# Earlier prefetch of the second layer's parameters, and its first modulation expansions interleaved with the previous residual normalisation

A Trainium2 kernel in raw Bass, reviewed for correctness before it was run.

## The reference

~~~python
import math
import jax, jax.numpy as jnp
from jax import lax
import numpy as np
D_MODEL = 1024
BATCH = 1
SEQ = 128
DEPTH = 2
DEC_BATCH = 1
DEC_SEQ = 256
PAST_LEN = 128
GRID_W = 64
HEAD_DIM = 64
DIFF_HEADS = 4
GQA_HEADS = 8
GQA_KV_HEADS = 2
GQA_GROUP = GQA_HEADS // GQA_KV_HEADS
DIFF_WIDTH = DIFF_HEADS * 2 * HEAD_DIM
GQA_WIDTH = GQA_HEADS * HEAD_DIM
KV_WIDTH = GQA_KV_HEADS * HEAD_DIM
MIX_WIDTH = DIFF_WIDTH + GQA_WIDTH
IN_COLS = 3 * DIFF_WIDTH + GQA_WIDTH + 2 * KV_WIDTH
IN_SPLITS = (DIFF_WIDTH, 2 * DIFF_WIDTH, 3 * DIFF_WIDTH,
             3 * DIFF_WIDTH + GQA_WIDTH, 3 * DIFF_WIDTH + GQA_WIDTH + KV_WIDTH)
D_FF = 2816
N_EXPERTS = 8
TOP_K = 2
N_DENSE = (DEPTH + 1) // 2
N_MOE = DEPTH // 2
Q_BLOCK = 128
ROPE_THETA = 10000.0
EPS = 1e-6
DEEPNORM_ALPHA = (2 * DEPTH) ** 0.25
DEEPNORM_BETA = (8 * DEPTH) ** -0.25
kernel_name = "hybrid_diffusion_diffattn_gqa_moe_step"
def layer_norm(x, g, b):
    xf = x.astype(jnp.float32)
    mu = jnp.mean(xf, axis=-1, keepdims=True)
    var = jnp.mean(jnp.square(xf - mu), axis=-1, keepdims=True)
    return ((xf - mu) * lax.rsqrt(var + EPS)).astype(x.dtype) * g + b
def rms_norm(x, g):
    xf = x.astype(jnp.float32)
    return (xf * lax.rsqrt(jnp.mean(xf * xf, axis=-1, keepdims=True) + EPS)).astype(x.dtype) * g
def axial_rope_tables(n_tokens, dtype):
    rows = n_tokens // GRID_W
    row = jnp.repeat(jnp.arange(rows, dtype=jnp.float32), GRID_W)
    col = jnp.tile(jnp.arange(GRID_W, dtype=jnp.float32), rows)
    n_freq = HEAD_DIM // 4
    inv = ROPE_THETA ** (-jnp.arange(n_freq, dtype=jnp.float32) / n_freq)
    ar = row[:, None] * inv
    ac = col[:, None] * inv
    ang = jnp.concatenate([ar, ar, ac, ac], axis=-1)
    return jnp.cos(ang).astype(dtype), jnp.sin(ang).astype(dtype)
def apply_axial_rope(x, cos, sin):
    x1, x2, x3, x4 = jnp.split(x, 4, axis=-1)
    rot = jnp.concatenate([-x2, x1, -x4, x3], axis=-1)
    shape = (1, cos.shape[0]) + (1,) * (x.ndim - 3) + (HEAD_DIM,)
    return x * cos.reshape(shape) + rot * sin.reshape(shape)
def sweep_query_blocks(fn, q):
    b, n = q.shape[:2]
    nb = n // Q_BLOCK
    blocks = jnp.moveaxis(q.reshape((b, nb, Q_BLOCK) + q.shape[2:]), 1, 0)
    out = lax.map(fn, blocks)
    return jnp.moveaxis(out, 0, 1).reshape((b, n) + out.shape[3:])
def diff_lambda_value(lp, lam_init):
    lpf = lp.astype(jnp.float32)
    return jnp.exp(jnp.sum(lpf[0] * lpf[1])) - jnp.exp(jnp.sum(lpf[2] * lpf[3])) + lam_init
def diff_attention(q, k, v, lam):
    scale = HEAD_DIM ** -0.5
    def block(qb):
        s = jnp.einsum('bqhcd,bkhcd->bchqk', qb, k).astype(jnp.float32) * scale
        p = jax.nn.softmax(s, axis=-1)
        a = p[:, 0] - lam * p[:, 1]
        return jnp.einsum('bhqk,bkhe->bqhe', a.astype(v.dtype), v)
    return sweep_query_blocks(block, q)
def gqa_attention(q, k, v):
    scale = HEAD_DIM ** -0.5
    def block(qb):
        b, nq = qb.shape[:2]
        qg = qb.reshape(b, nq, GQA_KV_HEADS, GQA_GROUP, HEAD_DIM)
        s = jnp.einsum('bqkgd,btkd->bkgqt', qg, k).astype(jnp.float32) * scale
        p = jax.nn.softmax(s, axis=-1).astype(v.dtype)
        o = jnp.einsum('bkgqt,btkd->bqkgd', p, v)
        return o.reshape(b, nq, GQA_HEADS, HEAD_DIM)
    return sweep_query_blocks(block, q)
def project_heads(h, w_in, qk_gain):
    b, n, _ = h.shape
    a_q, a_k, a_v, b_q, b_k, b_v = jnp.split(h @ w_in, list(IN_SPLITS), axis=-1)
    a_q = a_q.reshape(b, n, DIFF_HEADS, 2, HEAD_DIM)
    a_k = a_k.reshape(b, n, DIFF_HEADS, 2, HEAD_DIM)
    a_v = a_v.reshape(b, n, DIFF_HEADS, 2 * HEAD_DIM)
    b_q = rms_norm(b_q.reshape(b, n, GQA_HEADS, HEAD_DIM), qk_gain[0])
    b_k = rms_norm(b_k.reshape(b, n, GQA_KV_HEADS, HEAD_DIM), qk_gain[1])
    b_v = b_v.reshape(b, n, GQA_KV_HEADS, HEAD_DIM)
    return a_q, a_k, a_v, b_q, b_k, b_v
def mixer_output(a_q, a_k, a_v, b_q, b_k, b_v, lam, lam_init, subln_gain, w_out):
    o_a = rms_norm(diff_attention(a_q, a_k, a_v, lam), subln_gain) * (1.0 - lam_init)
    o_b = gqa_attention(b_q, b_k, b_v)
    b, n = o_a.shape[:2]
    o = jnp.concatenate([o_a.reshape(b, n, DIFF_WIDTH), o_b.reshape(b, n, GQA_WIDTH)], axis=-1)
    return o @ w_out
def ada_modulation(cond, w_ada, b_ada):
    m = jax.nn.silu(cond) @ w_ada + b_ada
    return jnp.split(m[..., None, :], 6, axis=-1)
def swiglu(h, wg, wu, wd):
    return (jax.nn.silu(h @ wg) * (h @ wu)) @ wd
def moe_swiglu(h, w_router, wg, wu, wd):
    logits = (h @ w_router).astype(jnp.float32)
    top_v, top_i = lax.top_k(logits, TOP_K)
    top_p = jax.nn.softmax(top_v, axis=-1)
    gates = jnp.sum(jax.nn.one_hot(top_i, N_EXPERTS, dtype=jnp.float32) * top_p[..., None], axis=-2)
    act = jax.nn.silu(jnp.einsum('bnd,edf->bnef', h, wg)) * jnp.einsum('bnd,edf->bnef', h, wu)
    act = act * gates.astype(h.dtype)[..., None]
    return jnp.einsum('bnef,efd->bnd', act, wd)
def channel_mixer(l, h, w_ffn_gate, w_ffn_up, w_ffn_down, w_router, w_moe_gate, w_moe_up, w_moe_down):
    if l % 2 == 0:
        i = l // 2
        return swiglu(h, w_ffn_gate[i], w_ffn_up[i], w_ffn_down[i])
    i = l // 2
    return moe_swiglu(h, w_router[i], w_moe_gate[i], w_moe_up[i], w_moe_down[i])
def setup_inputs(seed: int = 0) -> dict:
    key = jax.random.key(seed)
    ks = jax.random.split(key, 24)
    nrm = jax.random.normal
    f32 = jnp.float32
    col_scale = jnp.concatenate([
        jnp.ones((2 * DIFF_WIDTH,), f32), jnp.full((DIFF_WIDTH,), DEEPNORM_BETA, f32),
        jnp.ones((GQA_WIDTH + KV_WIDTH,), f32), jnp.full((KV_WIDTH,), DEEPNORM_BETA, f32)])
    return {
        "x_prompt": nrm(ks[0], (BATCH, SEQ, D_MODEL), f32),
        "x_sample": nrm(ks[1], (DEC_BATCH, DEC_SEQ, D_MODEL), f32),
        "cache_a_k": nrm(ks[2], (DEC_BATCH, DEPTH, PAST_LEN, DIFF_HEADS, 2, HEAD_DIM), f32),
        "cache_a_v": 0.5 * nrm(ks[3], (DEC_BATCH, DEPTH, PAST_LEN, DIFF_HEADS, 2 * HEAD_DIM), f32),
        "cache_b_k": nrm(ks[4], (DEC_BATCH, DEPTH, PAST_LEN, GQA_KV_HEADS, HEAD_DIM), f32),
        "cache_b_v": 0.5 * nrm(ks[5], (DEC_BATCH, DEPTH, PAST_LEN, GQA_KV_HEADS, HEAD_DIM), f32),
        "c": nrm(ks[6], (DEC_BATCH, D_MODEL), f32),
        "c_ctx": nrm(ks[7], (D_MODEL,), f32),
        "w_ada": nrm(ks[8], (DEPTH, D_MODEL, 6 * D_MODEL), f32) * D_MODEL ** -0.5,
        "b_ada": 0.01 * nrm(ks[9], (DEPTH, 6 * D_MODEL), f32),
        "w_in": nrm(ks[10], (DEPTH, D_MODEL, IN_COLS), f32) * D_MODEL ** -0.5 * col_scale,
        "w_out": nrm(ks[11], (DEPTH, MIX_WIDTH, D_MODEL), f32) * MIX_WIDTH ** -0.5 * DEEPNORM_BETA,
        "diff_lambda": 0.1 * nrm(ks[12], (DEPTH, 4, HEAD_DIM), f32),
        "diff_subln": 1.0 + 0.02 * nrm(ks[13], (DEPTH, 2 * HEAD_DIM), f32),
        "qk_norm_gain": 1.0 + 0.02 * nrm(ks[14], (DEPTH, 2, HEAD_DIM), f32),
        "ln_gain": 1.0 + 0.02 * nrm(ks[15], (DEPTH, 2, D_MODEL), f32),
        "ln_bias": 0.02 * nrm(ks[16], (DEPTH, 2, D_MODEL), f32),
        "w_ffn_gate": nrm(ks[17], (N_DENSE, D_MODEL, D_FF), f32) * D_MODEL ** -0.5,
        "w_ffn_up": nrm(ks[18], (N_DENSE, D_MODEL, D_FF), f32) * D_MODEL ** -0.5,
        "w_ffn_down": nrm(ks[19], (N_DENSE, D_FF, D_MODEL), f32) * D_FF ** -0.5 * DEEPNORM_BETA,
        "w_router": nrm(ks[20], (N_MOE, D_MODEL, N_EXPERTS), f32) * D_MODEL ** -0.5,
        "w_moe_gate": nrm(ks[21], (N_MOE, N_EXPERTS, D_MODEL, D_FF), f32) * D_MODEL ** -0.5,
        "w_moe_up": nrm(ks[22], (N_MOE, N_EXPERTS, D_MODEL, D_FF), f32) * D_MODEL ** -0.5,
        "w_moe_down": nrm(ks[23], (N_MOE, N_EXPERTS, D_FF, D_MODEL), f32) * D_FF ** -0.5 * DEEPNORM_BETA,
    }
def reference(x_prompt, x_sample, cache_a_k, cache_a_v, cache_b_k, cache_b_v, c, c_ctx,
              w_ada, b_ada, w_in, w_out, diff_lambda, diff_subln, qk_norm_gain, ln_gain, ln_bias,
              w_ffn_gate, w_ffn_up, w_ffn_down, w_router, w_moe_gate, w_moe_up, w_moe_down):
    rope_cos, rope_sin = axial_rope_tables(x_sample.shape[1], x_sample.dtype)
    xp, xs = x_prompt, x_sample
    ctx_a_k, ctx_a_v, ctx_b_k, ctx_b_v = [], [], [], []
    for l in range(DEPTH):
        lam_init = 0.8 - 0.6 * math.exp(-0.3 * l)
        lam = diff_lambda_value(diff_lambda[l], lam_init)
        p_sh1, p_sc1, p_g1, p_sh2, p_sc2, p_g2 = ada_modulation(c_ctx, w_ada[l], b_ada[l])
        s_sh1, s_sc1, s_g1, s_sh2, s_sc2, s_g2 = ada_modulation(c, w_ada[l], b_ada[l])
        hp = xp * (1 + p_sc1) + p_sh1
        a_q, a_k, a_v, b_q, b_k, b_v = project_heads(hp, w_in[l], qk_norm_gain[l])
        ctx_a_k.append(a_k)
        ctx_a_v.append(a_v)
        ctx_b_k.append(b_k)
        ctx_b_v.append(b_v)
        mix_p = mixer_output(a_q, a_k, a_v, b_q, b_k, b_v, lam, lam_init, diff_subln[l], w_out[l])
        xp = layer_norm(DEEPNORM_ALPHA * xp + p_g1 * mix_p, ln_gain[l, 0], ln_bias[l, 0])
        hs = xs * (1 + s_sc1) + s_sh1
        a_q, a_k, a_v, b_q, b_k, b_v = project_heads(hs, w_in[l], qk_norm_gain[l])
        a_q = apply_axial_rope(a_q, rope_cos, rope_sin)
        a_k = apply_axial_rope(a_k, rope_cos, rope_sin)
        b_q = apply_axial_rope(b_q, rope_cos, rope_sin)
        b_k = apply_axial_rope(b_k, rope_cos, rope_sin)
        a_k = jnp.concatenate([a_k, cache_a_k[:, l]], axis=1)
        a_v = jnp.concatenate([a_v, cache_a_v[:, l]], axis=1)
        b_k = jnp.concatenate([b_k, cache_b_k[:, l]], axis=1)
        b_v = jnp.concatenate([b_v, cache_b_v[:, l]], axis=1)
        mix_s = mixer_output(a_q, a_k, a_v, b_q, b_k, b_v, lam, lam_init, diff_subln[l], w_out[l])
        xs = layer_norm(DEEPNORM_ALPHA * xs + s_g1 * mix_s, ln_gain[l, 0], ln_bias[l, 0])
        hp = xp * (1 + p_sc2) + p_sh2
        ffn_p = channel_mixer(l, hp, w_ffn_gate, w_ffn_up, w_ffn_down,
                              w_router, w_moe_gate, w_moe_up, w_moe_down)
        xp = layer_norm(DEEPNORM_ALPHA * xp + p_g2 * ffn_p, ln_gain[l, 1], ln_bias[l, 1])
        hs = xs * (1 + s_sc2) + s_sh2
        ffn_s = channel_mixer(l, hs, w_ffn_gate, w_ffn_up, w_ffn_down,
                              w_router, w_moe_gate, w_moe_up, w_moe_down)
        xs = layer_norm(DEEPNORM_ALPHA * xs + s_g2 * ffn_s, ln_gain[l, 1], ln_bias[l, 1])
    new_cache_a_k = jnp.stack(ctx_a_k, axis=1)
    new_cache_a_v = jnp.stack(ctx_a_v, axis=1)
    new_cache_b_k = jnp.stack(ctx_b_k, axis=1)
    new_cache_b_v = jnp.stack(ctx_b_v, axis=1)
    return (xp, xs, new_cache_a_k, new_cache_a_v, new_cache_b_k, new_cache_b_v)
_drawn_inputs = setup_inputs
def setup_inputs(seed=0):
    import zlib
    import numpy as np
    out = dict(_drawn_inputs(seed))
    spreads = {}
    factors = {'cache_b_k': 6.212,
     'cache_b_v': 5.688,
     'b_ada': 3.907,
     'diff_lambda': 4.193,
     'diff_subln': 6.704,
     'qk_norm_gain': 2.697}
    for name, (base, spread) in spreads.items():
        noise = np.random.default_rng([zlib.crc32(name.encode()), seed]).standard_normal(out[name].shape)
        drawn = base * np.exp(spread * noise) if base else spread * noise
        out[name] = __import__('jax').numpy.asarray(drawn.astype(out[name].dtype))
    for name, factor in factors.items():
        out[name] = (out[name] * factor).astype(out[name].dtype)
    return out
~~~

## The kernel before

This version passed the check below.

Parts that the change does not touch are left out, as marked.

~~~python
import math
from contextlib import ExitStack
import numpy as np
import concourse.bass as bass
from concourse import mybir
F32 = mybir.dt.float32
F32R = mybir.dt.float32r
I32 = mybir.dt.int32
ALU = mybir.AluOpType
ACT = mybir.ActivationFunctionType
AX = mybir.AxisListType.X
P = 128
D = 1024
KD = D // P
DEPTH = 2
NT = 3
HD = 64
DH, GH, GKV = 4, 8, 2
DW = DH * 2 * HD
GW = GH * HD
KVW = GKV * HD
COLS = 3 * DW + GW + 2 * KVW
AQ, AK, AV, BQ, BK, BV = 0, DW, 2 * DW, 3 * DW, 3 * DW + GW, 3 * DW + GW + KVW
F = 2816
FC = 256
NCH = F // FC
NE = 8
GRID_W = 64
EPS = 1e-6
ALPHA = (2 * DEPTH) ** 0.25
SCALE = HD ** -0.5
TOKENS = NT * P
BT = 64
MAX_BLOCKS = TOKENS // BT
MAX_PAIRS = MAX_BLOCKS // 2
GU_SLOTS = 3
D_SLOTS = 3
GU_USES = [4, 4, 3]
UNITS = 24
NGROUPS = 14
POSTS = [(0, 1), (0, 2), (1, 1), (1, 2), (3, 0), (3, 1), (3, 2), (4, 0), (4, 1), (4, 2)]
GROUPS = [(0, 0), (0, 1), (0, 2), (1, 0), (1, 1), (1, 2), ("ca", 0), ("cb", 0),
          (3, 0), (3, 1), (3, 2), (4, 0), (4, 1), (4, 2)]
PIECE_COLS = [(0, 512), (512, 512), (1024, 512), (1536, 512), (2048, 256)]
C_ID, C_UP, C_ONES = 0, 128, 256
C_COS, C_SIN = 384, 512
C_SEL = 640
C_PIECE = 896
C_LOW = 920
C_IOTA = 984
C_END = C_IOTA + TOKENS
def shape_constants():
    c = np.zeros((P, C_END), np.float32)
    r = np.arange(P)
    c[:, C_ID:C_ID + P] = np.eye(P)
    c[:, C_UP:C_UP + P] = r[:, None] < r[None, :]
    c[:, C_IOTA:C_IOTA + TOKENS] = np.arange(TOKENS)
    c[:, C_ONES:C_ONES + P] = 1
    n_freq = HD // 4
    inv = np.float32(10000.0) ** (-np.arange(n_freq, dtype=np.float32) / n_freq)
    pos = np.arange(2 * P)
    ar = (pos // GRID_W).astype(np.float32)[:, None] * inv
    ac = (pos % GRID_W).astype(np.float32)[:, None] * inv
    ang = np.concatenate([ar, ar, ac, ac], axis=-1)
    sign = np.repeat(np.array([-1, 1, -1, 1], np.float32), n_freq)
# ... lines 66 to 71 left out
    e = np.arange(NE)
    c[:, C_LOW:C_LOW + 64] = (e[None, :] < e[:, None]).reshape(-1)
    return c
def tile_of_unit(v):
# ... lines 76 to 78 left out
PROJ_HALVES = 14
WEIGHT_PARTS = PROJ_HALVES + 3 * NCH
ACT_PARTS = 8 + 6 + 8
def ada_expands_before(j):
    return [0, 1, 2, 3, 4, 6, 8, 9, 10, 11, 12, 12][j]
def build(nc, x_prompt, x_sample, cache_a_k, cache_a_v, cache_b_k, cache_b_v, c, c_ctx, w_ada,
# ... lines 85 to 88 left out
    with ctx:
        def sb(name, shape, dt=F32):
            return ctx.enter_context(nc.sbuf_tensor(name, shape, dt))
        def sb_two(name, shape):
            with nc.sbuf_tensor(name, shape, F32) as values:
                pass
            return values, sb(name + "_parts", shape, F32R)
        def sem(name):
            return ctx.enter_context(nc.semaphore(name))
# ... lines 98 to 175 left out
        ps = ctx.enter_context(nc.psum_tensor("ps", [P, 8, 512], F32))
# ... lines 177 to 184 left out
        silu_done = sem("silu_done")
        ada_mm = sem("ada_mm")
        ada_row_copied = sem("ada_row_copied")
        ada_expanded = sem("ada_expanded")
        ada_exp_copied = sem("ada_exp_copied")
        x_ready = sem("x_ready")
        xT_mm = sem("xT_mm")
        hT_act = sem("hT_act")
# ... lines 193 to 223 left out
        proj_half_used = sem("proj_half_used")
        chunk_done = sem("chunk_done")
        router_loaded = sem("router_loaded")
        logit_mm = sem("logit_mm")
# ... lines 228 to 246 left out
        def ada_piece(l, j):
            src = w_ada[l].rearrange("(p k) n -> p k n", k=KD)[:, :, 512 * j:512 * j + 512]
            gu_plan.append((("w", src, 512), (ada_mm, 12 * l + j + 1)))
        DENSE = NT * NCH
        for l in range(DEPTH):
# ... lines 252 to 261 left out
            if l == 0:
                for ch in range(NCH):
                    gu_plan.append((("f", ch, 0), (gu_mm, NT * ch + NT)))
        n_static = len(gu_plan)
# ... lines 266 to 270 left out
        gu_static = list(used)
        first_gu = {0: 0, 1: 19 + NCH}
        dense_gu = 19
        def piece_view(k, w=512):
# ... lines 275 to 307 left out
        def _(sp):
            def load_chunk(slot, wg, wu, ch):
                for a, src in enumerate(gate_up_src(wg, wu, ch)):
                    sp.dma_start(chunk_view(slot)[:, :, a, :], src).then_inc(gu_landed[slot], 16)
            last_user = [None] * GU_SLOTS
            for k, ((kind, src, w), release) in enumerate(gu_plan):
                slot = gu_slot[k]
                if last_user[slot] is not None:
                    sp.wait_ge(*last_user[slot])
                last_user[slot] = release
# ... lines 318 to 321 left out
                else:
                    load_chunk(slot, w_ffn_gate[0], w_ffn_up[0], src)
                    for ch in ([] if src == 0 else [src - 1] if src < NCH - 1 else [src - 1, src]):
                        if ch == 0:
                            sp.wait_ge(out_mm, 6)
                        if ch >= D_SLOTS:
                            sp.wait_ge(chunk_done, ch - D_SLOTS + 1)
                        sp.dma_start(down_view(ch % D_SLOTS), down_src(w_ffn_down[0], ch)).then_inc(
                            d_landed[ch % D_SLOTS], 16)
            sp.wait_ge(out_mm, 12)
            with sp.Fori(0, NE) as t:
                for ch in range(NCH):
                    before = ch - 3 if ch >= 3 else [9, 10, 8][ch] - NCH
                    sp.wait_ge(chunk_done, t * NCH + (NCH + before + 1))
                    load_chunk(ch % GU_SLOTS, w_moe_gate[0, t], w_moe_up[0, t], ch)
                    sp.dma_start(down_view(ch % D_SLOTS), down_src(w_moe_down[0, t], ch)).then_inc(
                        d_landed[ch % D_SLOTS], 16)
        @block.gpsimd
        def _(pool):
            n_rstd = [0]
            def rstds(n, width):
                for _ in range(n):
                    n_rstd[0] += 1
                    pool.wait_ge(var_ready, n_rstd[0])
                    pool.tensor_tensor(rstd[:, 0:width], var_in[:, 0:width], neg_half[:, 0:width],
                                       ALU.pow).then_inc(rstd_ready, 1)
            def load_params(l):
                src = [(lam_in[:, :, :], diff_lambda[l].rearrange("a d -> (a d)").partition_broadcast(P)
                        .rearrange("p (a d) -> p a d", a=4)),
                       (subln[:, :], diff_subln[l].partition_broadcast(P)),
                       (qk_gain[:, :, :], qk_norm_gain[l].rearrange("a d -> (a d)").partition_broadcast(P)
                        .rearrange("p (a d) -> p a d", a=2)),
                       (bada[:, :], b_ada[l].rearrange("(j n) -> j n", n=512)),
                       (cache_a[:, 0, :], cache_a_k[0, l].rearrange("t h c d -> t (h c d)")),
                       (cache_a[:, 1, :], cache_a_v[0, l].rearrange("t h d -> t (h d)")),
                       (cache_b[:, 0, :], cache_b_k[0, l].rearrange("t h d -> t (h d)")),
                       (cache_b[:, 1, :], cache_b_v[0, l].rearrange("t h d -> t (h d)"))]
                for dst, s in src:
                    pool.dma_start(dst, s).then_inc(params_loaded, 16)
            def load_ln(l, which):
                pool.dma_start(ln_par[:, 0, :], ln_gain[l, which].partition_broadcast(P)).then_inc(ln_loaded, 16)
                pool.dma_start(ln_par[:, 1, :], ln_bias[l, which].partition_broadcast(P)).then_inc(ln_loaded, 16)
            pool.dma_start(cst[:, :], consts).then_inc(first_loaded, 16)
            pool.dma_start(cond_raw[:, 0, :], c_ctx.rearrange("(p k) -> p k", k=KD)).then_inc(first_loaded, 16)
            pool.dma_start(cond_raw[:, 1, :], c[0].rearrange("(p k) -> p k", k=KD)).then_inc(first_loaded, 16)
            pool.dma_start(x[:, 0, :], x_prompt[0]).then_inc(first_loaded, 16)
            pool.dma_start(x[:, 1:3, :], x_sample[0].rearrange("(i p) d -> p i d", p=P)).then_inc(first_loaded, 16)
            pool.dma_start(w_rt[:, :, :], w_router[0].rearrange("(k p) e -> p k e", p=P)).then_inc(router_loaded, 16)
            for l in range(DEPTH):
                if l:
                    pool.wait_ge(x_ready, 6)
                load_params(l)
                rstds(3, 8)
                rstds(3, 2)
                pool.wait_ge(post_done, 10 * l + 10)
                pool.wait_ge(qkv_copied, 15 * l + 15)
                pool.dma_start(new_a_k[0, l].rearrange("t h c d -> t (h c d)"), qkv[:, 0, AK:AV]).then_inc(stored, 16)
                pool.dma_start(new_a_v[0, l].rearrange("t h d -> t (h d)"), qkv[:, 0, AV:BQ]).then_inc(stored, 16)
                pool.dma_start(new_b_k[0, l].rearrange("t h d -> t (h d)"), qkv[:, 0, BK:BV]).then_inc(stored, 16)
                pool.dma_start(new_b_v[0, l].rearrange("t h d -> t (h d)"), qkv[:, 0, BV:COLS]).then_inc(stored, 16)
                rstds(3, 4)
                pool.wait_ge(oT_mm, 6 * l + 6)
                load_ln(l, 0)
                rstds(3, 1)
                pool.wait_ge(x_ready, 6 * l + 3)
                if l == 0:
                    pool.wait_ge(gu_mm, DENSE)
                load_ln(l, 1)
                rstds(3, 1)
            pool.wait_ge(x_ready, 12)
            pool.dma_start(y_prompt[0], x[:, 0, :]).then_inc(stored, 16)
            pool.dma_start(y_sample[0].rearrange("(i p) d -> p i d", p=P), x[:, 1:3, :]).then_inc(stored, 16)
            pool.wait_ge(stored, 16 * (4 * DEPTH + 2))
        @block.scalar
        def _(act):
            def copy_ada_row(l, j):
                a = 12 * l + j
                act.wait_ge(ada_mm, a + 1)
                if j >= 10:
                    dst = gate2_rows[:, j - 10, :]
                    if l:
                        act.wait_ge(ada_expanded, 16)
                else:
                    dst = ada_row[:, :]
                    if a:
                        act.wait_ge(ada_expanded, 16 * l + ada_expands_before(j))
                act.activation(dst, ps[0:2, 7, :], ACT.Copy).then_inc(ada_row_copied, 1)
            def split_proj_weight(l, h):
                g = PROJ_HALVES * l + h
                k, value, _, hi = proj_half(l, h)
                act.wait_ge(gu_landed[gu_slot[k]], gu_value[k])
                if g >= 3:
                    lb, hb = divmod(g - 3, PROJ_HALVES)
                    if hb % 2 == 0:
                        act.wait_ge(proj_half_used, PROJ_HALVES // 2 * lb + hb // 2 + 1)
                    elif hb < 10:
# ... lines 418 to 421 left out
            def split_ffn_weight(q):
# ... lines 423 to 429 left out
                else:
                    act.wait_ge(d_landed[ch % D_SLOTS], 16 * (ch // D_SLOTS + 1))
                    if ch >= 2:
                        act.wait_ge(chunk_done, ch - 1)
                act.activation(hi, value, ACT.Copy).then_inc(weight_hi, 1)
            def modulate(l, which):
                h = 2 * l + which
                hi = None if l and which else ffn_in_hi if which else proj_in_hi
                for kc in range(KD):
                    if kc % 2:
                        if hi is not None:
                            act.wait_ge(hT_dve, 4 * h + kc // 2 + 1)
                            act.activation(hi[:, kc, :], hT[:, kc, :], ACT.Copy).then_inc(input_hi, 1)
                        continue
                    act.wait_ge(xT_mm, 8 * h + kc + 1)
                    act.wait_ge(ada_exp_copied, 16 * l + (16 if which else 4))
                    b = 4 + kc % 2
                    act.activation(hT[:, kc, 0:P], ps[:, b, 0:P], ACT.Identity,
                                   bias=mod[:, 2 * which, kc, 0:1], scale=mod[:, 2 * which + 1, kc, 0:1])
                    act.activation(hT[:, kc, P:TOKENS], ps[:, b, P:TOKENS], ACT.Identity,
                                   bias=mod[:, 2 * which, kc, 1:2],
                                   scale=mod[:, 2 * which + 1, kc, 1:2]).then_inc(hT_act, 1)
                    if hi is not None:
                        act.wait_ge(hT_act, 4 * h + kc // 2 + 1)
                        act.activation(hi[:, kc, :], hT[:, kc, :], ACT.Copy).then_inc(input_hi, 1)
# ... lines 455 to 585 left out
            with act.Fori(0, NE) as t:
                nb = act.value_load(sched[0:1, bass.ds(t, 1)], min_val=1, max_val=MAX_BLOCKS)
                b0 = act.value_load(sched[0:1, bass.ds(t + (NE + 1), 1)], min_val=0, max_val=MAX_BLOCKS * NE)
                for ch in range(NCH):
                    s0 = b0 * NCH + nb * ch + DENSE
                    def rest(b):
                        copy_hiddenT(s0 + b, b, P)
# ... lines 593 to 597 left out
                    rest(0)
                act.wait_ge(chunk_done, t * NCH + 2 * NCH)
                def copy_y(b):
                    for h in range(2):
# ... lines 602 to 608 left out
        def _(dve):
# ... lines 610 to 615 left out
            def rstd_of(width, mean_scale, src):
                dve.tensor_scalar(var_in[:, 0:width], src, mean_scale, EPS, ALU.mult, ALU.add).then_inc(var_ready, 1)
                n_rstd[0] += 1
                dve.wait_ge(rstd_ready, n_rstd[0])
            def copy_expansion(l, k):
                dve.wait_ge(ada_expanded, 16 * l + k + 1)
                if k < 4 or 8 <= k < 12:
# ... lines 623 to 625 left out
                    ins = dve.tensor_scalar(dst, ps[:, 7, 0:8].rearrange("p (k a) -> p k a", a=2),
                                            float(s % 2), None, ALU.add)
                else:
                    k4 = k % 4
# ... lines 630 to 636 left out
            def input_rest(dst, value, hi):
                n_input[0] += 1
                dve.wait_ge(input_hi, n_input[0])
                dve.tensor_tensor(dst, value, hi.bitcast(F32), ALU.subtract).then_inc(input_lo, 1)
            def modulate(l, which):
                h = 2 * l + which
                hi = None if l and which else ffn_in_hi if which else proj_in_hi
                dve.wait_ge(ada_exp_copied, 16 * l + (16 if which else 4))
                for kc in range(1, KD, 2):
                    dve.wait_ge(xT_mm, 8 * h + kc + 1)
                    b = 4 + kc % 2
                    dve.tensor_scalar(hT[:, kc, 0:P], ps[:, b, 0:P], mod[:, 2 * which + 1, kc, 0:1],
                                      mod[:, 2 * which, kc, 0:1], ALU.mult, ALU.add)
                    dve.tensor_scalar(hT[:, kc, P:TOKENS], ps[:, b, P:TOKENS], mod[:, 2 * which + 1, kc, 1:2],
                                      mod[:, 2 * which, kc, 1:2], ALU.mult, ALU.add).then_inc(hT_dve, 1)
                    if hi is not None:
                        for q in ([0] if kc == 1 else [kc - 2, kc - 1]):
                            input_rest(hT_parts[:, q, :], hT[:, q, :], hi[:, q, :])
                if hi is not None:
                    input_rest(hT_parts[:, KD - 1, :], hT[:, KD - 1, :], hi[:, KD - 1, :])
            def rope(i, c0, heads):
# ... lines 658 to 680 left out
            def post(l, n, i):
                dve.wait_ge(qkv_copied, 15 * l + 3 * n + i + 1)
                c0 = {0: AQ, 1: AK, 3: BQ, 4: BK}[n]
                heads = {0: 8, 1: 8, 3: GH, 4: GKV}[n]
                ins = None
                if n >= 3:
                    v = qkv[:, i, c0:c0 + heads * HD].rearrange("p (h d) -> p h d", d=HD)
# ... lines 688 to 694 left out
            def lam(l):
# ... lines 696 to 702 left out
                link(dve.tensor_tensor(neg_lam[:, :], lam_exp[:, 1:2], lam_exp[:, 0:1], ALU.subtract))
                link(dve.tensor_scalar(neg_lam[:, :], neg_lam[:, :], -lam_init, None, ALU.add))
            def row_max(l, v):
                u = UNITS * l + v
# ... lines 707 to 710 left out
                link(dve.tensor_reduce(smax[:, v % 2, :], ps[:, b:b + 2, 0:nk], AX, ALU.max))
                dve.tensor_scalar(nbias[:, v % 2, :], smax[:, v % 2, :], -SCALE, None, ALU.mult).then_inc(max_done, 1)
            def combine(l, v):
                u = UNITS * l + v
# ... lines 715 to 718 left out
                if pr < 4:
                    link(ins)
                    link(dve.tensor_tensor(rlam[:, :], rinv[:, v % 4, 1:2], neg_lam[:, :], ALU.mult))
                    p1, p0 = prob[:, v % 2, 1, 0:nk], prob[:, v % 2, 0, 0:nk]
                    link(dve.tensor_scalar(p1, p1, rlam[:, 0:1], None, ALU.mult))
                    ins = dve.scalar_tensor_tensor(out=p0, in0=p0, scalar=rinv[:, v % 4, 0:1], in1=p1,
                                                   op0=ALU.mult, op1=ALU.add)
# ... lines 726 to 730 left out
                if pr >= 4:
                    dve.wait_ge(pT_mm, u + 1)
                    dve.tensor_copy(pT[:, v % 2, 0, 0:nk], ps[:, 4, 0:nk]).then_inc(pT_dve, 1)
            def copy_o(l, v):
                u = UNITS * l + v
                i, pr = tile_of_unit(v)
                dve.wait_ge(o_mm, u + 1)
                if pr < 4:
                    dve.tensor_copy(o[:, i, P * pr:P * pr + P], ps[:, 6, 0:P]).then_inc(o_copied, 1)
                    if pr == 3:
                        dve.wait_ge(o_copied, u + 1)
                        lam_init = 0.8 - 0.6 * math.exp(-0.3 * l)
                        v3 = o[:, i, 0:DW].rearrange("p (h d) -> p h d", d=2 * HD)
                        sq = squares[:, 0:DW].rearrange("p (h d) -> p h d", d=2 * HD)
                        link(dve.tensor_tensor(sq, v3, v3, ALU.mult))
                        link(dve.tensor_reduce(var_in[:, 0:DH], sq, AX, ALU.add))
                        rstd_of(DH, 1.0 / (2 * HD), var_in[:, 0:DH])
                        link(dve.tensor_tensor(v3, v3, rstd[:, 0:DH].unsqueeze(2).broadcast_to([P, DH, 2 * HD]),
                                               ALU.mult))
                        link(dve.scalar_tensor_tensor(out=v3, in0=v3, scalar=1.0 - lam_init,
                                                      in1=subln[:, :].unsqueeze(1).broadcast_to([P, DH, 2 * HD]),
                                                      op0=ALU.mult, op1=ALU.mult))
                else:
                    for cc in range(2):
                        hq = pr - 4 + 4 * cc
                        ins = dve.tensor_scalar(o[:, i, DW + HD * hq:DW + HD * hq + HD],
                                                ps[:, 6, HD * cc:HD * cc + HD],
                                                rinv[:, v % 4, cc:cc + 1], None, ALU.mult)
                    ins.then_inc(o_copied, 1)
            def residual(l, which, source, waits):
                e = 2 * l + which
                dve.wait_ge(ln_loaded, 32 * (e + 1))
                for i in range(NT):
                    waits(i)
                    cd = 0 if i == 0 else 1
                    link(dve.tensor_tensor(mixed.rearrange("p (a n) -> p a n", a=2), source(i),
                                           gate[:, cd, :].rearrange("p (a n) -> p a n", a=2), ALU.mult))
                    link(dve.scalar_tensor_tensor(out=x[:, i, :], in0=x[:, i, :], scalar=ALPHA, in1=mixed,
                                                  op0=ALU.mult, op1=ALU.add))
                    for a in range(2):
                        ins = dve.bn_stats(stats[:, a, :], x[:, i, 512 * a:512 * a + 512])
                    link(ins)
                    link(dve.bn_aggr(mv[:, :], stats[:, :, :]))
                    rstd_of(1, 1.0, mv[:, 1:2])
                    link(dve.tensor_scalar(x[:, i, :], x[:, i, :], mv[:, 0:1], rstd[:, 0:1],
                                           ALU.subtract, ALU.mult))
                    link(dve.tensor_tensor(x[:, i, :], x[:, i, :], ln_par[:, 0, :], ALU.mult))
                    dve.tensor_tensor(x[:, i, :], x[:, i, :], ln_par[:, 1, :], ALU.add).then_inc(x_ready, 1)
                    dve.wait_ge(x_ready, 3 * e + i + 1)
            def ffn_mul(s, k, w):
                dve.wait_ge(sil_ready, s + 1)
                dve.tensor_tensor(hid[:, k % 2, 0:w], sil[:, k % 2, 0:w], ps[:, 6 + k % 2, w:2 * w],
                                  ALU.mult).then_inc(hid_ready, 1)
            link(dve.memset(neg_half[:, :], -0.5))
            link(dve.memset(var_in[:, :], 1.0))
            dve.wait_ge(first_loaded, 80)
            for l in range(DEPTH):
                for k in range(4):
                    copy_expansion(l, k)
                weight_rest(*proj_half(l, 0)[1:])
                weight_rest(*proj_half(l, 1)[1:])
                modulate(l, 0)
                weight_rest(*proj_half(l, 2)[1:])
                lam(l)
                for n in range(5):
                    if 2 * n + 3 < 10:
                        weight_rest(*proj_half(l, 2 * n + 3)[1:])
                    for m, i in POSTS:
                        if m == n:
                            post(l, n, i)
                    if 2 * n + 4 < 10:
                        weight_rest(*proj_half(l, 2 * n + 4)[1:])
                for v in range(UNITS + 3):
                    if v < UNITS:
                        row_max(l, v)
                    if 2 <= v < UNITS + 2:
                        copy_pT(l, v - 2)
                    if 1 <= v <= UNITS:
                        combine(l, v - 1)
                    if v >= 3:
                        copy_o(l, v - 3)
                    q, r = divmod(v, 3)
                    if q < 8 and r == 2:
                        for k in EXPAND_OF[4 + q]:
                            copy_expansion(l, k)
                weight_rest(*proj_half(l, 10)[1:])
                weight_rest(*proj_half(l, 11)[1:])
                for i in range(NT):
                    for hf in range(2):
                        part = (slice(None), slice(4 * hf, 4 * hf + 4), slice(P * i, P * i + P))
                        input_rest(hT_parts[part], ps[:, 2 * i + hf, :].rearrange("p (k t) -> p k t", k=4),
                                   proj_in_hi[part])
                weight_rest(*proj_half(l, 12)[1:])
                weight_rest(*proj_half(l, 13)[1:])
                if l == 0:
                    weight_rest(*ffn_part(0))
                    weight_rest(*ffn_part(1))
                residual(l, 0, lambda i: ps[:, 2 * i:2 * i + 2, :],
                         lambda i: dve.wait_ge(out_mm, 6 * l + 3 + i + 1))
                for k in range(12, 16):
                    copy_expansion(l, k)
                modulate(l, 1)
                if l == 0:
                    weight_rest(*ffn_part(2))
                    for s in range(DENSE + 1):
                        if s:
                            dve.wait_ge(hidT_copied, s)
                            b = (s - 1) % 2
                            dve.tensor_tensor(hidT_lo[:, b, :, :],
                                              ps[:, 6 + b, 0:FC].rearrange("p (f t) -> p f t", f=2),
                                              hidT_hi[:, b, :, :].bitcast(F32), ALU.subtract).then_inc(hidT_rest, 1)
                        if s + 3 < DENSE:
                            weight_rest(*ffn_part(s + 3))
                        if s < DENSE:
                            ffn_mul(s, s, FC)
                    residual(l, 1, lambda i: ps[:, 2 * i:2 * i + 2, :],
                             lambda i: dve.wait_ge(chunk_done, NCH))
            dve.wait_ge(logit_mm, 1)
            link(dve.tensor_copy(logit[:, :, :], ps[:, 0, 0:NT * NE].rearrange("p (i e) -> p i e", i=NT)))
            link(dve.tensor_reduce(top[:, :], logit[:, :, :], AX, ALU.max))
            dve.tensor_tensor(expo[:, :, :], logit[:, :, :], top[:, :].unsqueeze(2).broadcast_to([P, NT, NE]),
                              ALU.subtract).then_inc(top_ready, 1)
            pr3 = pair[:, :].rearrange("p (i e f) -> p i e f", i=NT, e=NE)
            pr4 = pair2[:, :].rearrange("p (i e f) -> p i e f", i=NT, e=NE)
            for i in range(NT):
                other = logit[:, i, :].unsqueeze(1).broadcast_to([P, NE, NE])
                own = logit[:, i, :].unsqueeze(2).broadcast_to([P, NE, NE])
                dve.tensor_tensor(pr3[:, i], other, own, ALU.is_gt)
                ins = dve.tensor_tensor(pr4[:, i], other, own, ALU.is_equal)
            link(ins)
            low = cst[:, C_LOW:C_LOW + 64]
            link(dve.tensor_tensor(pair2[:, :].rearrange("p (i q) -> p i q", i=NT),
                                   pair2[:, :].rearrange("p (i q) -> p i q", i=NT),
                                   low.unsqueeze(1).broadcast_to([P, NT, 64]), ALU.mult))
            link(dve.tensor_tensor(pair[:, :], pair[:, :], pair2[:, :], ALU.add))
            link(dve.tensor_reduce(place[:, :, :].rearrange("p i e -> p (i e)"),
                                   pair[:, :].rearrange("p (q f) -> p q f", f=NE), AX, ALU.add))
            dve.tensor_scalar(chosen[:, :, :], place[:, :, :], 1.5, None, ALU.is_lt).then_inc(chosen_ready, 1)
            dve.wait_ge(chosen_ready, 1)
            dve.wait_ge(expo_ready, 1)
            link(dve.tensor_tensor(gates[:, :, :], expo[:, :, :], chosen[:, :, :], ALU.mult))
            link(dve.tensor_reduce(gsum[:, :], gates[:, :, :], AX, ALU.add))
            link(dve.reciprocal(gsum[:, :], gsum[:, :]))
            link(dve.tensor_tensor(gates[:, :, :], gates[:, :, :], gsum[:, :].unsqueeze(2).broadcast_to([P, NT, NE]),
                                   ALU.mult))
            dve.wait_ge(prefix_mm, 1)
            ranks = rank[:, :, 0:NE]
            link(dve.memset(rank[:, :, :], 0.0))
            link(dve.tensor_scalar(ranks, ps[:, 0, 32:32 + NT * NE].rearrange("p (i e) -> p i e", i=NT),
                                   10000.0, None, ALU.add))
            link(dve.tensor_tensor(ranks, ranks, chosen[:, :, :], ALU.mult))
            link(dve.tensor_scalar(rank[:, :, :], rank[:, :, :], -10000.0, None, ALU.add))
            link(dve.tensor_copy(counts[:, :], ps[:, 0, 64:64 + NE]))
            link(dve.memset(blocks[:, NE:NE + 1], 1.0))
# ... lines 885 to 906 left out
            def select(e):
                for i in range(NT):
                    ins = dve.tensor_scalar(pick[:, i, :], cst[:, C_IOTA:C_IOTA + TOKENS], rank[:, i, e], None,
                                            ALU.is_equal)
                ins.then_inc(pick_ready, 1)
            select(slice(0, 1))
            with dve.Fori(0, NE) as t:
# ... lines 914 to 930 left out
                def copy_gates_from(b):
                    copy_gates(b)
                    if b + 1 < MAX_PAIRS:
                        with dve.If(nb > 2 * b + 2):
# ... lines 935 to 937 left out
                            copy_gates_from(b + 1)
                for ch in range(NCH):
                    s0 = b0 * NCH + nb * ch + DENSE
                    each_block(dve, nb, lambda b: ffn_mul(s0 + b, b, P))
                    if ch == 0:
                        select(bass.ds(t + 1, 1))
# ... lines 944 to 952 left out
            dve.wait_ge(spread_added, 6 * NE + 1)
            residual(1, 1, lambda i: y_acc[:, i, :].rearrange("p (a n) -> p a n", a=2), lambda i: None)
        @block.tensor
        def _(pe):
            def ada_rows(l, j, k):
# ... lines 958 to 965 left out
                pe.matmul(ps[0:2, 7, :], cst[0:12, C_PIECE + 2 * j:C_PIECE + 2 * j + 2], bada[:, :],
                          start=False, stop=True).then_inc(ada_mm, 1)
            def ada_expand(l, k):
                if k < 4 or 8 <= k < 12:
# ... lines 970 to 985 left out
                ins.then_inc(ada_expanded, 1)
            def turn_x(l, which):
                h = 2 * l + which
                if h:
                    pe.wait_ge(x_ready, 3 * h)
                for kc in range(KD):
                    if kc >= 2:
# ... lines 993 to 1021 left out
            def project(l, n):
# ... lines 1023 to 1026 left out
                for half in range(2):
                    project_half(l, 2 * n + half, [(3 * n + i) % 4 for i in range(NT)],
                                 bank_free if half == 0 else lambda i: None, qkv_mm)
            def turn_qk(l, gs):
                for g in gs:
# ... lines 1032 to 1093 left out
                t = slice(P * i, P * i + P)
                for q in range(4):
                    kc = 4 * half + q
                    ins = split_products(ps[:, 6 + s % 2, :], ffn_in_hi[:, kc, t], hT_parts[:, kc, t], hi[:, q, :],
                                         lo[:, q, :], kc == 0, kc == KD - 1)
                if half:
                    ins.then_inc(gu_mm, 1)
            def turn_hidden(s, k):
                pe.wait_ge(hid_ready, s + 1)
                for f in range(2):
                    ins = pe.transpose(ps[:, 6 + k % 2, P * f:P * f + P], hid[:, k % 2, P * f:P * f + P], ident)
                ins.then_inc(hidT_mm, 1)
            def down(s):
                ch, i = divmod(s, NT)
                lo, hi = [w.rearrange("p (f n) -> p f n", f=2) for w in ffn_part(3 * ch + 2)[1:]]
                pe.wait_ge(hidT_rest, s + 1)
                for n in range(2):
                    c = slice(512 * n, 512 * n + 512)
                    for f in range(2):
                        ins = split_products(ps[:, 2 * i + n, :], hidT_hi[:, s % 2, f, :], hidT_lo[:, s % 2, f, :],
                                             hi[:, f, c], lo[:, f, c], ch == 0 and f == 0, ch == NCH - 1 and f == 1)
                return ins
            pe.wait_ge(first_loaded, 80)
            pe.wait_ge(silu_done, 1)
            pe.wait_ge(params_loaded, 128)
            for l in range(DEPTH):
                k0 = first_gu[l]
                if l:
                    pe.wait_ge(params_loaded, 128 * (l + 1))
                    pe.wait_ge(x_ready, 6)
                for j in range(4):
                    ada_rows(l, j, k0 + j)
                    ada_expand(l, j)
                turn_x(l, 0)
                pe.wait_ge(input_lo, ACT_PARTS * l + 8)
                for n, gs in enumerate(QT_AFTER):
                    project(l, n)
                    turn_qk(l, gs)
                pe.wait_ge(qkv_copied, 15 * l + 15)
                pe.wait_ge(qt_copied, NGROUPS * (l + 1))
                for v in range(UNITS + 2):
                    if v < UNITS:
                        scores(l, v)
                    if 1 <= v <= UNITS:
                        turn_p(l, v - 1)
                    if v >= 2:
                        weigh_v(l, v - 2)
                    q, r = divmod(v, 3)
                    if q < 8 and r == 1:
                        ada_rows(l, 4 + q, k0 + 9 + q)
                    if q < 8 and r == 2:
                        for k in EXPAND_OF[4 + q]:
                            ada_expand(l, k)
                pe.wait_ge(o_copied, UNITS * (l + 1))
                for i in range(NT):
                    for hf in range(2):
                        for m in range(4):
                            ins = pe.transpose(ps[:, 2 * i + hf, P * m:P * m + P],
                                               o[:, i, P * (4 * hf + m):P * (4 * hf + m) + P], ident)
                        ins.then_inc(oT_mm, 1)
                pe.wait_ge(input_lo, ACT_PARTS * l + 14)
                for h in range(10, PROJ_HALVES):
                    project_half(l, h, [2 * i + (h - 10) // 2 for i in range(NT)], lambda i: None, out_mm)
                pe.wait_ge(x_ready, 6 * l + 3)
                for k in range(12, 16):
                    ada_expand(l, k)
                turn_x(l, 1)
                pe.wait_ge(ada_exp_copied, 16 * (l + 1))
                if l == 0:
                    pe.wait_ge(input_lo, ACT_PARTS)
                    for s in range(DENSE + 1):
# ... lines 1165 to 1175 left out
                        if s:
# ... lines 1177 to 1180 left out
                            if pi == NT - 1:
                                ins.then_inc(chunk_done, 1)
            pe.wait_ge(router_loaded, 16)
            for i in range(NT):
# ... lines 1185 to 1236 left out
            with pe.Fori(0, NE) as t:
# ... lines 1238 to 1263 left out
                pe.wait_ge(xgT_copied, b0 + nb)
                for ch in range(NCH):
                    slot = ch % GU_SLOTS
                    pe.wait_ge(gu_landed[slot], t * (32 * GU_USES[slot]) + 32 * (gu_static[slot] + ch // 3 + 1))
                    pe.wait_ge(d_landed[slot], t * (16 * GU_USES[slot]) + 16 * (GU_USES[slot] + ch // 3 + 1))
                    w, wd = chunk_view(slot), down_view(slot)
                    s0 = b0 * NCH + nb * ch + DENSE
                    first, last = ch == 0, ch == NCH - 1
                    def rest(b):
                        if b + 1 < MAX_BLOCKS:
# ... lines 1274 to 1279 left out
                            with pe.Else():
                                turn_half(s0 + b, b)
                                down_half(s0 + b, b, wd, first, last).then_inc(chunk_done, 1)
                        else:
                            turn_half(s0 + b, b)
                            down_half(s0 + b, b, wd, first, last).then_inc(chunk_done, 1)
                    gate_up_half(0, w, 0)
                    gate_up_half(0, w, 1)
# ... lines 1288 to 1325 left out
QT_AFTER = [range(0, 0), range(0, 3), range(3, 6), range(6, 8), range(8, 14)]
EXPAND_OF = {4: [4, 5], 5: [6, 7], 6: [8], 7: [9], 8: [10], 9: [11], 10: [], 11: []}
_INS = ["x_prompt", "x_sample", "cache_a_k", "cache_a_v", "cache_b_k", "cache_b_v", "c", "c_ctx", "w_ada",
        "b_ada", "w_in", "w_out", "diff_lambda", "diff_subln", "qk_norm_gain", "ln_gain", "ln_bias",
        "w_ffn_gate", "w_ffn_up", "w_ffn_down", "w_router", "w_moe_gate", "w_moe_up", "w_moe_down"]
_OUTS = [(1, 128, 1024), (1, 256, 1024), (1, 2, 128, 4, 2, 64), (1, 2, 128, 4, 128),
         (1, 2, 128, 2, 64), (1, 2, 128, 2, 64)]
def kernel(**inputs):
# ... lines 1334 to 1340 left out
    for name, a in arrays.items():
        args.append(nc.dram_tensor(name, a.shape, mybir.dt.from_np(a.dtype), kind="ExternalInput").ap())
    for i, shape in enumerate(_OUTS):
        args.append(nc.dram_tensor(f"out_{i}", shape, F32, kind="ExternalOutput").ap())
# ... lines 1345 to 1348 left out
~~~

## The change

The start of layer 1 should overlap the end of layer 0. GpSimd loads layer 1's small parameters and caches during the dense feed-forward, once attention and the twelve modulation rows of layer 0 are finished. TensorE starts on the first four modulation rows of layer 1 without waiting for the last layer norm of layer 0. VectorE copies their expansions after each of the three token tiles of that norm, so less is left to do before the next modulation once `x` is ready.

~~~diff
--- before.py
+++ after.py
@@ -367,11 +367,10 @@
             pool.dma_start(x[:, 0, :], x_prompt[0]).then_inc(first_loaded, 16)
             pool.dma_start(x[:, 1:3, :], x_sample[0].rearrange("(i p) d -> p i d", p=P)).then_inc(first_loaded, 16)
             pool.dma_start(w_rt[:, :, :], w_router[0].rearrange("(k p) e -> p k e", p=P)).then_inc(router_loaded, 16)
             for l in range(DEPTH):
-                if l:
-                    pool.wait_ge(x_ready, 6)
-                load_params(l)
+                if l == 0:
+                    load_params(0)
                 rstds(3, 8)
                 rstds(3, 2)
                 pool.wait_ge(post_done, 10 * l + 10)
                 pool.wait_ge(qkv_copied, 15 * l + 15)
@@ -384,8 +383,10 @@
                 load_ln(l, 0)
                 rstds(3, 1)
                 pool.wait_ge(x_ready, 6 * l + 3)
                 if l == 0:
+                    pool.wait_ge(ada_mm, 12)
+                    load_params(1)
                     pool.wait_ge(gu_mm, DENSE)
                 load_ln(l, 1)
                 rstds(3, 1)
             pool.wait_ge(x_ready, 12)
@@ -756,9 +757,9 @@
                         ins = dve.tensor_scalar(o[:, i, DW + HD * hq:DW + HD * hq + HD],
                                                 ps[:, 6, HD * cc:HD * cc + HD],
                                                 rinv[:, v % 4, cc:cc + 1], None, ALU.mult)
                     ins.then_inc(o_copied, 1)
-            def residual(l, which, source, waits):
+            def residual(l, which, source, waits, between=lambda i: None):
                 e = 2 * l + which
                 dve.wait_ge(ln_loaded, 32 * (e + 1))
                 for i in range(NT):
                     waits(i)
@@ -776,18 +777,20 @@
                                            ALU.subtract, ALU.mult))
                     link(dve.tensor_tensor(x[:, i, :], x[:, i, :], ln_par[:, 0, :], ALU.mult))
                     dve.tensor_tensor(x[:, i, :], x[:, i, :], ln_par[:, 1, :], ALU.add).then_inc(x_ready, 1)
                     dve.wait_ge(x_ready, 3 * e + i + 1)
+                    between(i)
             def ffn_mul(s, k, w):
                 dve.wait_ge(sil_ready, s + 1)
                 dve.tensor_tensor(hid[:, k % 2, 0:w], sil[:, k % 2, 0:w], ps[:, 6 + k % 2, w:2 * w],
                                   ALU.mult).then_inc(hid_ready, 1)
             link(dve.memset(neg_half[:, :], -0.5))
             link(dve.memset(var_in[:, :], 1.0))
             dve.wait_ge(first_loaded, 80)
             for l in range(DEPTH):
-                for k in range(4):
-                    copy_expansion(l, k)
+                if l == 0:
+                    for k in range(4):
+                        copy_expansion(l, k)
                 weight_rest(*proj_half(l, 0)[1:])
                 weight_rest(*proj_half(l, 1)[1:])
                 modulate(l, 0)
                 weight_rest(*proj_half(l, 2)[1:])
@@ -842,10 +845,13 @@
                         if s + 3 < DENSE:
                             weight_rest(*ffn_part(s + 3))
                         if s < DENSE:
                             ffn_mul(s, s, FC)
+                    def next_expansions(i):
+                        for k in ([0], [1], [2, 3])[i]:
+                            copy_expansion(1, k)
                     residual(l, 1, lambda i: ps[:, 2 * i:2 * i + 2, :],
-                             lambda i: dve.wait_ge(chunk_done, NCH))
+                             lambda i: dve.wait_ge(chunk_done, NCH), next_expansions)
             dve.wait_ge(logit_mm, 1)
             link(dve.tensor_copy(logit[:, :, :], ps[:, 0, 0:NT * NE].rearrange("p (i e) -> p i e", i=NT)))
             link(dve.tensor_reduce(top[:, :], logit[:, :, :], AX, ALU.max))
             dve.tensor_tensor(expo[:, :, :], logit[:, :, :], top[:, :].unsqueeze(2).broadcast_to([P, NT, NE]),
@@ -1119,9 +1125,8 @@
             for l in range(DEPTH):
                 k0 = first_gu[l]
                 if l:
                     pe.wait_ge(params_loaded, 128 * (l + 1))
-                    pe.wait_ge(x_ready, 6)
                 for j in range(4):
                     ada_rows(l, j, k0 + j)
                     ada_expand(l, j)
                 turn_x(l, 0)
~~~

## The check

The check is the build for the chip, then a run in the instruction-level simulator with its race detector on. The run must end, and the outputs must be finite and agree with the reference within bounds. The ways it can end:

A. it passes
B. a data race: two accesses to the same memory (SBUF, PSUM or DRAM) that nothing orders, a PSUM bank conflict among them
C. a semaphore race: a wait that different increments can meet, or an increment or clear that is not ordered with a wait and can change what the wait sees
D. deadlock or hang: instructions wait on each other for ever, whether the build finds the cycle, the simulator stops, or the run times out
E. NaN or inf turns up in an output or on the way
F. wrong values: finite, but they differ from the reference by more than the check allows
G. a read of memory that was never written or still holds another tile's data, or an access out of bounds
H. the build refuses the kernel: no space, an operand or instruction that the hardware rules do not allow, or a check of the builder such as low-precision accumulation
I. the chip stops the program with an error

## The review, before the run

**Parameter buffers (GpSimd DMA against layer 0's readers).** `load_params(1)` overwrites `lam_in`, `subln`, `qk_gain`, `bada`, `cache_a` and `cache_b`. It now runs after `pool.wait_ge(x_ready, 6 * l + 3)` with l = 0, and after `ada_mm` 12.
- `lam_in`, `qk_gain` and `subln` are read in VectorE's `lam`, `post` and `copy_o`. All of these precede the third `x_ready` increment in program order.
- The caches are read during layer 0 attention. That precedes `out_mm`, which `residual(0, 0)` waits for before it raises `x_ready`.
- `bada` is read last in `ada_rows(0, 11)`, whose final matmul raises `ada_mm` to 12.

No named parameter still has a layer 0 reader.

**Counts on `params_loaded`.** Eight DMAs of 16 give 128 per layer. The second set cannot start until layer 0's users are past their wait on 128. TensorE waits for 256 before layer 1's rows. Partial increments satisfy neither wait.

**PSUM bank 7.** TensorE may now enter `ada_rows(1, 0)` while VectorE is in `residual(0, 1)`. That residual reads `ps[:, 2 * i:2 * i + 2, :]`, banks 0 to 5, while rows and expansions use bank 7. The last feed-forward use of bank 7 is s = 31. `down(31)` waits for `hidT_rest` 32, which follows ScalarE's copy and VectorE's subtraction from the bank. `down(32)` comes later still, so no feed-forward reader of bank 7 is left. Banks 4 and 5 are next written by `turn_x(1, 0)`, which keeps its own `pe.wait_ge(x_ready, 3 * h)` = 6. That wait also protects its read of `x`.

**Row and expansion handshake.** Before layer 1, TensorE has already waited for `ada_exp_copied` 16.
- Row 0 raises `ada_mm` to 13. ScalarE copies it, and `ada_expand(1, 0)` raises `ada_expanded` to 17.
- VectorE takes k = 0 after tile 0, k = 1 after tile 1, and k = 2 and 3 after tile 2, ending at `ada_exp_copied` 20. Both `modulate(1, 0)` bodies wait for 16 + 4 = 20.
- The old copies at the loop head are now under `if l == 0`, so nothing is copied twice.

**Deadlock.** VectorE's wait for 17 after tile 0 needs four things.
- Parameters: these are issued before GpSimd's `gu_mm` wait.
- The weight piece: `first_gu[1]` is 30. Pieces 30 to 32 refill the slots of dense chunks, which `gu_mm` releases, and piece 33 needs only `ada_mm` 13.
- The row copy: `copy_ada_row(1, 0)` waits for `ada_mm` 13 and `ada_expanded` 16.
- TensorE past `down(32)`: this needs no residual.

None of these needs `x_ready` above 3. The variance handshake with `rstds(3, 1)` keeps its order, because `between(i)` runs after the tile's rstd has been consumed. The ScalarE section between the layers is not shown. An `x_ready` 6 wait there would close a cycle, but its row copy needs no such wait.

**`mod` and `gate`.** Expansions 0 to 3 write the first shift and scale in `mod`, last read by `modulate(0, 0)`. The remaining `residual(0, 1)` tiles read `gate`, which expansions 4 to 7 and 12 to 15 fill, so the early copies leave it intact.

**ScalarE running ahead.** `copy_ada_row(1, 3)` needs `ada_mm` 16, which follows the copy of expansion 2 and therefore `x_ready` 6. Weight splitting after the four rows is thus as late as before. Even after row 0 alone it follows every `down` read, through TensorE order.

**Weights, shapes, numerics.** Slot releases, operand shapes, PSUM flags and arithmetic are unchanged. `([0], [1], [2, 3])[i]` covers NT = 3.

**Least trusted place.** The SBUF layout is not shown. The odd waits before `load_ln` (`oT_mm`, `gu_mm`) may mean that `ln_par` shares memory with other phases. If a feed-forward scratch buffer overlapped `cache_a` or another parameter, the early load would race with it. In the shown code the parameters are addressed as whole tensors of their own, and nothing indicates such an overlap.

Chances: A 0.82, B 0.07, C 0.01, D 0.05, E 0.01, F 0.02, G 0.01, H 0.005, I 0.005.

Forecast: A

## The result

The version passed the check.

## Which parts matter

Each of these was run through the same check:

- the change without its part at lines 371 to 373 (from `if l:`) of the kernel before: failed with a data race ("RaceCondition: Single-core race (core 0) / WRITE(bada) without proper synchronization with prior op READ(bada) which is PE instruction #2286, but this WRITE is only synchronized with PE instructions through #2264. The current op is SDMA packets on SWDGE queue 0 (qPoolDynamic) engines 0,1,2,3,4,5,6,7,8,9,10,11 (#33 on engine 0). / Prior Instruction I-7408 :  PE Matmult out=[dt.float32@ps_set+3584:[[4096, 2], [1, 512]]] in=[dt.float32@bada_set:[[512, 12], [1, 512]], dt.float32@cst_set+902:[[1368, 12], [1, 2]]] start_tensor_calc=False stop_tensor_calc=True ")
- the change without its part at lines 846 to 1123 (from `residual(l, 1, lambda i: ps[:, 2 * i:2 * i + 2, :],`) of the kernel before: deadlocked ("DeadlockException: Deadlock detected! / simulate(): machine quiescent with 48 timeline(s) still parked — deadlock: /   core 0 I-1097: parked on SemWait { wait: SyncWait { sync_type: semaphore, id: 112, ant_name: Some("ada_mm"), wait_mode: sem_ge_imm, wait_value: Some(14), wait_reg: None }, receive_overhead_ns: 4 }")

## Why

The change moves three things together: the load of layer 1's parameters, TensorE's first four rows of layer 1, and VectorE's copies of their expansions. It holds because no moved piece waits for a step that in turn waits for that piece.

**Cycle through the residual.** In code order, VectorE finishes a tile in `residual(0, 1)`, raises `x_ready`, then calls `between(i)`. After tile 0 `x_ready` stands at 4, and `copy_expansion(1, 0)` waits for `ada_expanded` 17. TensorE raises that in `ada_expand(1, 0)`. Before it come `pe.wait_ge(params_loaded, 128 * (l + 1))`, which is 256, and the row. GpSimd issues the second 128 after `x_ready` 3 and `ada_mm` 12, ahead of its own `gu_mm` wait. Nothing shown on this path needs `x_ready` above 3.

Two small slips would close a cycle (not run):
- Keeping `pe.wait_ge(x_ready, 6)` would hold TensorE until tile 2, while VectorE waits after tile 0 for TensorE.
- Loading layer 1's parameters only after `x_ready` 6 would do the same through `params_loaded`.

**Each expansion copied once.** The loop-head copies are now under `if l == 0`, so layer 1's come only from `next_expansions`. The run without lines 846 to 1123 keeps that guard but loses `next_expansions`, and TensorE waits for `x_ready` 6 again. No code then copies expansions 0 to 3 of layer 1. It deadlocked with a waiter for `ada_mm` 14, which is row 1 of layer 1 (12 + 1 + 1). In code order TensorE finishes row 0 and its expansion before row 1, so the likely holder is TensorE ahead of row 1, waiting for an expansion copy that never comes. The guarding line inside `ada_rows` is left out above. The waiter may be ScalarE in `copy_ada_row` or SP releasing a slot, since both wait for that value.

**Parameters loaded once.** The run without the part at lines 371 to 373 keeps the old loop-head load as well as the new one. The tool names a write of `bada` against a matmul reading `cst_set+902`. Since 902 = `C_PIECE` + 2·3, this is row j = 3. GpSimd had already waited for `ada_mm` 12, which covers layer 0's row 3, so the row belongs to layer 1. The old wait for `x_ready` 6 no longer protects it. `x_ready` reaches 6 before `between(2)` runs, and TensorE may still be reading `bada` then. In the old order the load came before layer 1's rows, which waited for its completion.

**Old readers of the parameters.** `lam`, `post` and `copy_o` precede the third `x_ready` increment on VectorE. That increment follows `out_mm` 6, which follows the attention and row 11 on TensorE. By this chain `ada_mm` 12 looks already implied. Whether that wait could be dropped was not run.

**PSUM and `x`.** The residual reads banks 0 to 5, and the early rows and expansions use bank 7. `turn_x(1, 0)` still waits for `pe.wait_ge(x_ready, 3 * h)`, which is 6, before it reads `x`.

**Not settled.** The second run removes the copies and restores the TensorE wait together, so neither is isolated. No run isolates the position of `load_params(1)`. ScalarE's code between the layers is left out. The pass shows that it holds no fatal wait, but not which waits it holds.

## On a chip

The pass does not show that the overlap saves time. By the Trainium skill's SBUF page, descriptors for a DMA issued from GpSimd can stall while VectorE holds the shared port pair in a 2-port mode, so the early load may land later on a chip. By the code, the `params_loaded` wait still keeps TensorE's first read behind it.

## The review in hindsight

The forecast was right. The deciding step was the deadlock section: "VectorE's wait for 17 after tile 0 needs four things", followed by a check that "None of these needs `x_ready` above 3". That is the question the change turns on, because a copy placed inside the residual waits for TensorE before the residual has finished raising `x_ready`.

The review also noted that the old copies are now under `if l == 0`, "so nothing is copied twice". The second run shows the other side of that guard: without the new copies in the residual, nothing copies them at all. The parameter section looked for layer 0 readers of each buffer and found none left. The first run shows the opposite hazard, a second load meeting layer 1's readers, which the moved call avoids by running once.

One step leaned on lines left out above. That `ada_mm` 16 "follows the copy of expansion 2" was stated without a quoted wait. The second run agrees with such a wait, since row 1 never came through when expansion 0 was not copied. No real flaw in the result follows from this.

## What to carry to other kernels

When work moves from a loop head into the previous phase, remove it from the old place and check that each trip still runs it exactly once. Here a leftover second load raced with the new trip's readers, and a guarded-off copy with no new home deadlocked. For work put between the steps of a phase, list everything it waits for and check that none of it needs a step of that phase that has not yet run. An old wait ahead of an overwrite may no longer protect the buffer once its readers have moved: check for each reader that it is either finished before the wait is met or held until the write has landed.
